# A change to a kernel

A Trainium2 kernel in raw Bass. Each change is traced through the code before it is run; then its result is given, and at the end why.

## The inputs

From the reference program:

~~~python
D_MODEL = 1024
BATCH = 1
SEQ = 512
DEPTH = 1
N_BRANCH = 4
BRANCH_WIDTH = D_MODEL // 4
HEAD_DIM = 64
N_HEADS_SB = BRANCH_WIDTH // HEAD_DIM
N_HEADS_FOX = BRANCH_WIDTH // HEAD_DIM
D_CONV_A = BRANCH_WIDTH
D_SB = N_HEADS_SB * HEAD_DIM
D_FOX = N_HEADS_FOX * HEAD_DIM
D_CONF = BRANCH_WIDTH
CONV_A_WIDTH = 3
CONF_WIDTH = 31
Q_BLOCK = 128
D_IN_PROJ = 3 * D_CONV_A + 3 * D_SB + 3 * D_FOX + N_HEADS_FOX + 2 * D_CONF
N_GROUPS = 4
EXPERTS_PER_GROUP = 8
N_EXPERTS = N_GROUPS * EXPERTS_PER_GROUP
TOP_K_IN_GROUP = 2
D_EXPERT = D_MODEL // 4
EPS = 1e-6
kernel_name = "hybrid_gated_mixers_hmoe"
_drawn_inputs = setup_inputs
def setup_inputs(seed: int = 0) -> dict:
    key = jax.random.key(seed)
    ks = jax.random.split(key, 24)
    f32 = jnp.float32
    def nrm(k, shape, fan_in):
        return jax.random.normal(k, shape, f32) * (fan_in ** -0.5)
    def gain(k, shape):
        return 1.0 + 0.02 * jax.random.normal(k, shape, f32)
    def small(k, shape):
        return 0.02 * jax.random.normal(k, shape, f32)
    return {
        "x": jax.random.normal(ks[0], (BATCH, SEQ, D_MODEL), f32),
        "mix_norm_g": gain(ks[1], (DEPTH, D_MODEL)),
        "w_in": nrm(ks[2], (DEPTH, D_MODEL, D_IN_PROJ), D_MODEL),
        "b_forget": jax.random.uniform(ks[3], (DEPTH, N_HEADS_FOX), f32, 1.0, 5.0),
        "conv_a_w": nrm(ks[4], (DEPTH, CONV_A_WIDTH, D_CONV_A), CONV_A_WIDTH),
        "conf_dw_w": nrm(ks[5], (DEPTH, CONF_WIDTH, D_CONF), CONF_WIDTH),
        "conf_dw_b": small(ks[6], (DEPTH, D_CONF)),
        "conf_ln_g": gain(ks[7], (DEPTH, D_CONF)),
        "conf_ln_b": small(ks[8], (DEPTH, D_CONF)),
        "w_branch": nrm(ks[9], (DEPTH, N_BRANCH, BRANCH_WIDTH, D_MODEL), BRANCH_WIDTH),
        "w_gate": nrm(ks[10], (DEPTH, N_BRANCH, D_MODEL, D_MODEL), D_MODEL),
        "b_gate": small(ks[11], (DEPTH, N_BRANCH, D_MODEL)),
        "w_out": nrm(ks[12], (DEPTH, D_MODEL, D_MODEL), D_MODEL),
        "ffn_norm_g": gain(ks[13], (DEPTH, D_MODEL)),
        "w_router_group": nrm(ks[14], (DEPTH, D_MODEL, N_GROUPS), D_MODEL),
        "w_router_expert": nrm(ks[15], (DEPTH, D_MODEL, N_GROUPS, EXPERTS_PER_GROUP), D_MODEL),
        "w_expert_gate": nrm(ks[16], (DEPTH, N_EXPERTS, D_MODEL, D_EXPERT), D_MODEL),
        "w_expert_up": nrm(ks[17], (DEPTH, N_EXPERTS, D_MODEL, D_EXPERT), D_MODEL),
        "w_expert_down": nrm(ks[18], (DEPTH, N_EXPERTS, D_EXPERT, D_MODEL), D_EXPERT),
        "final_norm_g": gain(ks[19], (D_MODEL,)),
    }
def setup_inputs(seed=0):
    import zlib
    import numpy as np
    out = dict(_drawn_inputs(seed))
    spreads = {}
    factors = {'conf_dw_b': 2.875,
     'conf_ln_g': 4.015,
     'conf_ln_b': 11.432,
     'b_gate': 5.959,
     'final_norm_g': 7.978,
     'ffn_norm_g': 3.2}
    for name, (base, spread) in spreads.items():
        noise = np.random.default_rng([zlib.crc32(name.encode()), seed]).standard_normal(out[name].shape)
        drawn = base * np.exp(spread * noise) if base else spread * noise
        out[name] = __import__('jax').numpy.asarray(drawn.astype(out[name].dtype))
    for name, factor in factors.items():
        out[name] = (out[name] * factor).astype(out[name].dtype)
    return out
~~~

## The kernel

This version passes the check below. Parts that the changes do not touch are left out, as marked.

~~~python
from contextlib import ExitStack
import numpy as np
import concourse.bass as bass
from concourse import mybir
from concourse.alu_op_type import AluOpType as ALU
ACT = mybir.ActivationFunctionType
AX = mybir.AxisListType
F32 = mybir.dt.float32
F32R = mybir.dt.float32r
BF16 = mybir.dt.bfloat16
I32 = mybir.dt.int32
class Steps:
# ... lines 13 to 18 left out
    def done(self, n=None):
        self.eng.wait_ge(self.sem, self.n if n is None else n)
    def link(self, ins):
        self.mark(ins)
        self.done()
def hybrid_trunk(nc, x, mix_norm_g, w_in, b_forget, conv_a_w, conf_dw_w, conf_dw_b, conf_ln_g,
                 conf_ln_b, w_branch, w_gate, b_gate, w_out, ffn_norm_g, w_router_group,
                 w_router_expert, w_expert_gate, w_expert_up, w_expert_down, final_norm_g, out):
    P = 128
    T, D = x.shape[1], x.shape[2]
    NT = T // P
    KC = D // P
# ... lines 31 to 35 left out
    NE = w_expert_gate.shape[1]
    NG = w_router_group.shape[2]
    EG = NE // NG
    FE = w_expert_gate.shape[3]
    CA_W, CF_W = conv_a_w.shape[1], conf_dw_w.shape[1]
# ... lines 41 to 49 left out
    UC = 256
# ... lines 51 to 54 left out
    CG = D // UC
# ... lines 56 to 60 left out
    out_v = out[0].rearrange("(t p) d -> t p d", p=P)
# ... lines 62 to 71 left out
    main = ExitStack()
    with main:
        def region():
            return ExitStack()
        def sb(ctx, name, shape, dt=F32):
            return ctx.enter_context(nc.sbuf_tensor(name, [P] + list(shape), dt))
        def sem(name):
            return main.enter_context(nc.semaphore(name))
        ident = sb(main, "ident", [P])
# ... lines 81 to 89 left out
        stat = sb(main, "stat", [3, NT])
        NROW = CA_W + CF_W + 3
        ch = sb(main, "ch", [BJ, NROW])
        bg = sb(main, "bg", [NB * KC])
        bf = sb(main, "bf", [NH])
        expert_i = sb(main, "expert_i", [NE])
        from_last = sb(main, "from_last", [NE])
        val = sb(main, "val", [NT, 2], I32)
        pos = sb(main, "pos", [NT, 2], I32)
        cw = sb(main, "cw", [2, NT])
# ... lines 100 to 106 stand in the diff
        fv = sb(short, "fv", [NT, BW])
        ab = sb(short, "ab", [BJ, T])
        cu = sb(short, "cu", [BJ, CF_W - 1 + T])
# ... lines 110 to 139 left out
        xh = sb(mix, "xh", [KC, T], F32R)
# ... lines 141 to 154 left out
        a2.close()
        a3 = region()
        hsum = sb(a3, "hsum", [KC, T])
        a3.close()
        mix.close()
        reach.close()
# ... lines 161 to 173 stand in the diff
        re = sb(moe, "re", [4, NT, NE])
        ro = sb(moe, "ro", [2, NT, NE])
        rs = sb(moe, "rs", [14, NT])
        rposf = sb(moe, "rposf", [NT, 2])
        rmask = sb(moe, "rmask", [NT, NE], BF16)
# ... lines 179 to 185 stand in the diff
        hid = sb(moe, "hid", [FE])
        hidh = sb(moe, "hidh", [FE // P, P], F32R)
# ... lines 188 to 193 stand in the diff
            "pool_step act_step dve_step consts small_in tabs_ready x0 x1 x2s x3 sq_done root xn_ready "
            "xt_psum xt_hi xt_ready raw0 raw1 br0 br1 hi_ready split_ready unit_used "
            "tabs_psum free_p0 free_p1 "
            "ln_in ln_mean ln_cent ln_sq ln_var ln_root ln_norm ln_act y_ready ff_abs ff_ln ff_ready "
            "fbc_ready dc_psum dc_out dq_psum dq_out "
            "z_psum sp_ln sp_max sp_mask acc_done w_exp w_mask o_hi o_split wv_done "
# ... lines 200 to 214 stand in the diff
            n = UNIT_OF[name]
            eng.wait_ge(proj_free[n % 2], 2 * (n // 2 + 1))
        STEPS = NH * NT
# ... lines 218 to 221 left out
            return n // NT, n % NT, (n % NT + 1) * P
        def head_rows(h):
            per = P // HD
# ... lines 225 to 230 stand in the diff
            for t in range(NT):
                sp_e.dma_start(xt[:, t, :], x_v[t]).then_inc(x_in[t], 16)
                if t == 0:
                    sp_e.dma_start(gmix[:, :], mix_norm_g.to_broadcast([P, D])).then_inc(S["g_in"], 16)
# ... lines 235 to 247 left out
            sp_e.wait_ge(S["consts"], 1)
            sp_e.dma_start(slot_dram.rearrange("(p a) o -> p (a o)", p=P), fill[:, :, :].rearrange("p t e -> p (t e)")).then_inc(S["tab_init"], 16)
            with sp_e.Fori(0, NB) as g:
                for cg in range(CG):
                    s = (GATE0 + cg) % 2
                    sp_e.wait_ge(S["split_ready"], g * CG + GATE0 + cg - 1)
# ... lines 254 to 257 left out
            for t in range(NT):
                sp_e.dma_start(x2[:, t, :], x_v[t]).then_inc(S["x2_in"], 16)
            for cg in range(CG):
                load_unit(OUT0 + cg, w_out_v[:, :, cg * UC:(cg + 1) * UC])
            sp_e.wait_ge(S["h_split"], KC // 2)
            sp_e.dma_start(gffn[:, :], ffn_norm_g.to_broadcast([P, D])).then_inc(S["g_in"], 16)
            def load_expert(w, k, e, slot):
                sp_e.wait_ge(S["e_split"], 2 * w + 2)
# ... lines 266 to 273 stand in the diff
            sp_e.dma_start(gfin[:, :], final_norm_g.rearrange("(o d) -> o d", o=1).to_broadcast([P, D])).then_inc(S["g_in"], 16)
            for t in range(NT):
                sp_e.wait_ge(S["xn2_ready"], t + 1)
# ... lines 277 to 308 stand in the diff
            st = Steps(pool, S["pool_step"])
            def select(t, cols, op, fill_v, base, step, mult, view=None):
                ap = t[:, 0:cols] if view is None else view
                return pool.affine_select(out=ap, in_=ap, compare_op=op, fill=fill_v, base=base,
                                          pattern=[[step, cols]], channel_multiplier=mult)
            for t, v in ((ident, 0.0), (causal, 1.0), (neg_tri, -1.0), (neg_one, -1.0), (avg, 1.0 / BW),
# ... lines 315 to 330 left out
            pool.sem_inc(S["consts"], 1)
# ... lines 332 to 338 left out
                    pool.wait_ge(S["sp_max"], n + 1)
                    select(None, P, ALU.is_gt, 0.0, 0, 1, -1, view=sp[:, h % 2, kt, q0:q0 + P]).then_inc(S["sp_mask"], 1)
# ... lines 341 to 347 stand in the diff
            pool.wait_ge(S["pos_ready"], 1)
            for t in range(NT):
                for j in range(2):
                    pool.indirect_dma_start(out=slot_dram[:, :], out_offset=bass.IndirectOffsetOnAxis(ap=pos[:, t, j:j + 1], axis=0),
                                            in_=val[:, t, j:j + 1], in_offset=None, bounds_check=NE * T - 1,
                                            oob_is_err=False).then_inc(S["tab_w"], 16)
            pool.wait_ge(S["xn_out"], 16 * NT)
            pool.wait_ge(S["idx_ready"], 1)
            st.done()
            pool.sem_inc(S["ye_free"], 2)
            last_token = pool.to_reg(T - 1)
            last_row = pool.to_reg(2 * T - 1)
# ... lines 360 to 366 stand in the diff
                pool.indirect_dma_start(out=xg[:, s, :], out_offset=None, in_=xn_dram[:, :],
                                        in_offset=bass.IndirectOffsetOnAxis(ap=gather_i[:, s, :], axis=0),
                                        bounds_check=last_token, oob_is_err=False).then_inc(g_full[s], 16)
            def scatter(E, q):
                s = q % 2
                pool.wait_ge(S["y_out"], E * 2 + 4)
                pool.wait_ge(S["consts"], 1)
                pool.tensor_copy(scatter_i[:, s, :], slots_f[:, bass.ds(E, 1)]).then_inc(S["scatter_col"], 1)
                pool.wait_ge(S["scatter_col"], E + 1)
                turn()
                pool.indirect_dma_start(out=y_dram[:, :], out_offset=bass.IndirectOffsetOnAxis(ap=scatter_i[:, s, :], axis=0),
                                        in_=ye[:, s, :], in_offset=None, bounds_check=last_row,
                                        oob_is_err=False).then_inc(scattered[s], 16)
# ... lines 380 to 397 stand in the diff
            with pool.Fori(0, LOOPS - 1) as i:
                four(0, i)
            four(0, LOOPS - 1, last=True)
            most = pool.value_load(flag[0:1, 0:1], min_val=0, max_val=T)
            with pool.If(most > P):
                with pool.Fori(1, NT) as c:
# ... lines 404 to 408 left out
        def _(act):
            st = Steps(act, S["act_step"])
            act.wait_ge(S["consts"], 1)
            for t in range(NT):
# ... lines 413 to 415 left out
                act.activation(junk[:, :], xt[:, t, :], ACT.Square, accum_out=stat[:, 0, t:t + 1]).then_inc(S["sq_done"], 1)
            act.wait_ge(S["sq_done"], NT)
            act.activation(stat[:, 1, :], stat[:, 0, :], ACT.Sqrt, bias=eps[:, 0:1], scale=1.0 / D).then_inc(S["root"], 1)
            for c in range(KC):
                act.wait_ge(S["xt_psum"], c + 1)
                act.activation(xh[:, c, :], bank[c % 4][:, :], ACT.Copy).then_inc(S["xt_hi"], 1)
            def split_hi(u, n):
                s = u % 2
                act.wait_ge(raw_full[s], 16 * (u // 2 + 1))
                if u >= OUT0 + 2:
                    act.wait_ge(S["out_ps"], 2 * (u - OUT0 - 1))
                elif 2 <= u < NP:
                    act.wait_ge(S["unit_used"], u - 1)
                act.activation(wh[:, s, 0:n], raw[:, s, 0:n], ACT.Copy).then_inc(S["hi_ready"], 1)
            for u in range(2):
                split_hi(u, KC * PROJ[u][2])
            for u, (name, _, cols) in enumerate(PROJ):
# ... lines 433 to 435 left out
                if name in ("u", "ax", "ab", "sk", "fk"):
                    dst = {"u": cu[:, :, CF_W - 1:], "ax": axb, "ab": ab, "sk": k_s, "fk": k_f}[name]
                    for j in range(BJ):
                        act.activation(dst[:, j, :], pair[j][:, :], ACT.Copy).then_inc(free, 1)
# ... lines 440 to 442 left out
                elif name in ("sq", "fq"):
                    for j in range(BJ):
                        act.activation({"sq": q_s, "fq": q_f}[name][:, j, :], pair[j][:, :], ACT.Copy, scale=SCALE).then_inc(free, 1)
                elif name == "sv":
                    for j in range(2):
                        act.activation(sv[:, 2 * j:2 * j + 2, :], pair[j][:, :].rearrange("p (t n) -> p t n", t=2), ACT.Copy).then_inc(free, 1)
                elif name == "fv":
                    for t in range(NT):
                        act.activation(fv[:, t, :], bank[4 + t][:, 0:BW], ACT.Copy).then_inc(free, 1)
                if u + 2 < NP:
                    split_hi(u + 2, KC * PROJ[u + 2][2])
            for j in range(BJ):
                act.wait_ge(S["ln_cent"], j + 1)
                act.activation(axb[:, j, :], sg[:, j, :], ACT.Square).then_inc(S["ln_sq"], 1)
# ... lines 457 to 459 left out
            for j in range(BJ):
                act.wait_ge(S["ln_norm"], j + 1)
                act.activation(axb[:, j, :], sg[:, j, :], ACT.Silu, bias=ch[:, j, lnb:lnb + 1], scale=ch[:, j, lng:lng + 1]).then_inc(S["ln_act"], 1)
# ... lines 463 to 465 left out
            for n in range(STEPS + 4):
# ... lines 467 to 482 left out
                if n >= 4 and n % NT == NT - 1:
# ... lines 484 to 486 left out
                    act.activation(yh[r:r + HD, 1, j, :], bank[4 + h % 2][r:r + HD, :], ACT.Copy).then_inc(S["o_hi"], 1)
            for h in range(NH):
# ... lines 489 to 491 left out
                act.activation(dcum[:, h, :], bank[6 + h % 2][:, :], ACT.Copy).then_inc(S["dc_out"], 1)
            for n in range(STEPS + 3):
                if n < STEPS:
                    h, qt, m = fox_step(n)
                    act.wait_ge(S["l_bias"], n + 1)
                    act.activation(lg[:, n % 2, 0:m], lg[:, n % 2, 0:m], ACT.Exp, bias=small[:, n % 2, 2:3],
                                   accum_out=small[:, n % 2, 3:4]).then_inc(S["l_exp"], 1)
                if 1 <= n < STEPS + 1:
# ... lines 500 to 503 left out
                    act.activation(pt[:, 0:qt + 1, qt * P:(qt + 1) * P], bank[6 + (n - 1) % 2][:, 0:m].rearrange("p (k q) -> p k q", q=P),
                                   ACT.Copy).then_inc(S["pt_out"], 1)
                if n >= NT and n % NT == 2:
# ... lines 507 to 509 left out
                    act.activation(yh[r:r + HD, 2, j, :], bank[4 + h % 2][r:r + HD, :], ACT.Copy).then_inc(S["fo_hi"], 1)
# ... lines 511 to 517 left out
            def gate_hi(g, cg):
                s = (GATE0 + cg) % 2
                act.wait_ge(raw_full[s], (g * (CG // 2) + (GATE0 + cg) // 2 + 1) * 16)
                act.wait_ge(br_full[s], (g * (CG // 2) + cg // 2 + 1) * 16)
                act.wait_ge(S["br_ps"], g * (2 * CG) + 2 * cg + BR0 - 2)
                act.activation(wh[:, s, :], raw[:, s, :], ACT.Copy).then_inc(S["hi_ready"], 1)
# ... lines 524 to 532 left out
            for c in range(0, KC, 2):
                act.wait_ge(S["h_add"], KC * NB)
                act.activation(xh[:, c:c + 2, :], hsum[:, c:c + 2, :], ACT.Copy).then_inc(S["h_hi"], 1)
            for cg in range(CG):
                split_hi(OUT0 + cg, KC * UC)
            act.wait_ge(S["x2_ready"], 2 * CG)
            for t in range(NT):
                act.activation(xn2[:, t, :], x2[:, t, :], ACT.Square, accum_out=stat[:, 0, t:t + 1]).then_inc(S["sq2"], 1)
            act.wait_ge(S["sq2"], NT)
            act.activation(stat[:, 1, :], stat[:, 0, :], ACT.Sqrt, bias=eps[:, 0:1], scale=1.0 / D).then_inc(S["root2"], 1)
            for c in range(0, KC, 2):
                act.wait_ge(S["xt2_ps"], c + 1)
                act.activation(xt2[:, c, :], bank[4 + c % 4][:, :], ACT.Copy).then_inc(S["xt2_a"], 1)
            act.wait_ge(S["lg_d"], 1)
# ... lines 547 to 591 stand in the diff
            start_pass(0)
            with act.Fori(0, LOOPS - 1) as i:
                four(0, i)
            four(0, LOOPS - 1, last=True)
            most = act.value_load(flag[0:1, 0:1], min_val=0, max_val=T)
            with act.If(most > P):
                with act.Fori(1, NT) as c:
                    start_pass(c)
                    with act.Fori(0, LOOPS - 1) as i:
# ... lines 601 to 609 stand in the diff
        def _(dve):
            st = Steps(dve, S["dve_step"])
            def stt(out_, a, s, b, o0, o1):
                return dve.scalar_tensor_tensor(out=out_, in0=a, scalar=s, in1=b, op0=o0, op1=o1)
            def lo(dst, src, hi):
                return dve.tensor_tensor(dst, src, hi.bitcast(F32), ALU.subtract)
            def head_lo(name, g, h):
                j, r = head_rows(h)
                dve.wait_ge(S[f"{name}_hi"], h + 1)
                lo(yl[r:r + HD, g, j, :], bank[4 + h % 2][r:r + HD, :], yh[r:r + HD, g, j, :]).then_inc(S[f"{name}_split"], 1)
            def residual(cg):
                if cg == 0:
                    dve.wait_ge(S["x2_in"], 16 * NT)
                for b in range(2):
                    dve.wait_ge(S["out_ps"], 2 * cg + b + 1)
                    cols = slice(cg * UC, (cg + 1) * UC)
                    dve.tensor_tensor(x2[:, 2 * b:2 * b + 2, cols], x2[:, 2 * b:2 * b + 2, cols],
                                      bank[2 * (cg % 2) + b][:, :].rearrange("p (t n) -> p t n", t=2), ALU.add).then_inc(S["x2_ready"], 1)
            dve.wait_ge(S["root"], 1)
            st.link(dve.reciprocal(stat[:, 2, :], stat[:, 1, :]))
            dve.wait_ge(S["g_in"], 16)
            for t in range(NT):
                stt(xt[:, t, :], xt[:, t, :], stat[:, 2, t:t + 1], gmix[:, :], ALU.mult, ALU.mult).then_inc(S["xn_ready"], 1)
            for c in range(KC):
                dve.wait_ge(S["xt_hi"], c + 1)
                lo(xl[:, c, :], bank[c % 4][:, :], xh[:, c, :]).then_inc(S["xt_ready"], 1)
# ... lines 636 to 639 left out
            def split_lo(u, n):
                s = u % 2
                dve.wait_ge(S["hi_ready"], u + 1)
                lo(wl[:, s, 0:n], raw[:, s, 0:n], wh[:, s, 0:n]).then_inc(S["split_ready"], 1)
# ... lines 644 to 658 left out
            for u, (name, _, cols) in enumerate(PROJ):
# ... lines 660 to 666 left out
                if name == "ac":
                    evacuated(dve, "ax")
                    dve.wait_ge(S["unit_used"], u + 1)
                    for j in range(BJ):
                        dve.tensor_tensor(ca[:, j, CA_W - 1:], axb[:, j, :], pair[j][:, :], ALU.mult).then_inc(proj_free[u % 2], 1)
# ... lines 672 to 701 left out
            for j in range(BJ):
                dve.tensor_tensor(sg[:, j, :], sg[:, j, :], ab[:, 1, :], ALU.mult).then_inc(S["ln_norm"], 1)
# ... lines 704 to 708 left out
            stt(ff[:, 3, :, :], ff[:, 0, :, :], 0.0, ff[:, 2, :, :], ALU.min, ALU.subtract).then_inc(S["ff_ready"], 1)
            for n in range(STEPS):
# ... lines 711 to 714 left out
                stt(sp[:, h % 2, kt, q0:], bank[n % 4][:, q0:], 0.0, tmp[:, n % 2, q0:], ALU.max, ALU.add).then_inc(S["sp_max"], 1)
# ... lines 716 to 727 left out
            dve.sem_inc(S["dq_out"], 1)
            dve.wait_ge(S["dc_out"], NH)
            for n in range(STEPS + 1):
                if n < STEPS:
# ... lines 732 to 738 left out
                    dve.sem_inc(S["l_max"], 1)
                    st.link(dve.tensor_tensor(sm[:, 1:2], sm[:, 0:1], dq[:, qt, h:h + 1], ALU.add))
                    dve.tensor_tensor(sm[:, 2:3], dq[:, qt, h:h + 1], sm[:, 1:2], ALU.subtract).then_inc(S["l_bias"], 1)
                if n >= 1:
# ... lines 743 to 746 left out
                    dve.tensor_scalar(lg[:, (n - 1) % 2, 0:m], lg[:, (n - 1) % 2, 0:m], sm[:, 4:5], None, ALU.mult).then_inc(S["l_norm"], 1)
# ... lines 748 to 750 left out
            def gate_lo(g, cg):
                s = (GATE0 + cg) % 2
                dve.wait_ge(S["hi_ready"], g * CG + GATE0 + cg + 1)
                lo(wl[:, s, :], raw[:, s, :], wh[:, s, :]).then_inc(S["split_ready"], 1)
            def gate_sum(g, cg):
                for m in range(2):
# ... lines 757 to 759 left out
                    dve.tensor_tensor(gp[:, m, :], gs[:, m, :], bank[2 + m][:, :], ALU.mult).then_inc(S["gate_free"], 1)
                    dve.wait_ge(S["gate_free"], d + 3)
                    dve.tensor_tensor(hsum[:, 2 * cg + m, :], hsum[:, 2 * cg + m, :], gp[:, m, :], ALU.add).then_inc(S["h_add"], 1)
            dve.wait_ge(S["h_zero"], 1)
            dve.sem_inc(S["gate_free"], 2)
            with dve.Fori(0, NB) as g:
                for cg in range(CG):
                    gate_lo(g, cg)
                    if cg >= 1:
                        gate_sum(g, cg - 1)
                gate_sum(g, CG - 1)
# ... lines 771 to 777 stand in the diff
                    residual(cg - 1)
            residual(CG - 1)
            dve.wait_ge(S["root2"], 1)
            st.link(dve.reciprocal(stat[:, 2, :], stat[:, 1, :]))
            dve.wait_ge(S["g_in"], 48)
            for t in range(NT):
                stt(xn2[:, t, :], x2[:, t, :], stat[:, 2, t:t + 1], gffn[:, :], ALU.mult, ALU.mult).then_inc(S["xn2_ready"], 1)
            for c in range(1, KC, 2):
                dve.wait_ge(S["xt2_ps"], c + 1)
                dve.tensor_copy(xt2[:, c, :], bank[4 + c % 4][:, :]).then_inc(S["xt2_b"], 1)
            dve.wait_ge(S["lg_ps"], 1)
# ... lines 789 to 807 left out
            dve.tensor_tensor(rmask[:, :, :], ro[:, 0, :, :], ro[:, 1, :, :], ALU.add).then_inc(S["m_ready"], 1)
# ... lines 809 to 817 left out
            st.link(stt(re[:, 0, :, :], bank[1][:, 0:NT * NE].rearrange("p (t e) -> p t e", e=NE), float(NE),
                        expert_i[:, :].unsqueeze(1).to_broadcast([P, NT, NE]), ALU.mult, ALU.add))
            for j in range(2):
                st.link(dve.tensor_tensor(re[:, 1 + j, :, :], re[:, 0, :, :], ro[:, j, :, :], ALU.mult))
                st.link(dve.reduce_sum(rposf[:, :, j:j + 1], re[:, 1 + j, :, :], AX.X))
            st.link(dve.reduce_max(rs[:, 10, 0:1], bank[1][:, NT * NE:(NT + 1) * NE], AX.X))
            st.link(dve.tensor_copy(flag[:, :], rs[:, 10, 0:1]))
# ... lines 825 to 864 stand in the diff
            four(0, LOOPS - 1, last=True)
            most = dve.value_load(flag[0:1, 0:1], min_val=0, max_val=T)
            with dve.If(most > P):
                with dve.Fori(1, NT) as c:
                    start_pass(c)
# ... lines 870 to 884 stand in the diff
                seq = []
                for lh, ll, rh, rlo in pairs:
                    seq += [(lh, rh), (lh, rlo), (ll, rh)]
                for n, (a, b) in enumerate(seq):
                    last = nc.tensor.matmul(dst, a, b, start=start and n == 0, stop=stop and n == len(seq) - 1)
                return last
            pe.wait_ge(S["consts"], 1)
# ... lines 892 to 903 left out
            nc.tensor.transpose(bank[7][:, P:P + NB * KC], gb_rows[0:NB * KC, :], ident[0:NB * KC, 0:NB * KC]).then_inc(S["tabs_psum"], 1)
            pe.wait_ge(S["tabs_ready"], 1)
            for u, (name, _, cols) in enumerate(PROJ):
# ... lines 907 to 914 left out
                wv = [w[:, s, 0:KC * cols].rearrange("p (c n) -> p c n", c=KC) for w in (wh, wl)]
                if name in ("sv", "fv"):
                    for t in range(NT):
                        tok = slice(t * P, (t + 1) * P)
                        dst = bank[4 + 2 * s + t // 2][:, (t % 2) * UC:(t % 2) * UC + cols] if name == "sv" else bank[4 + t][:, 0:cols]
# ... lines 920 to 1008 left out
            pe.sem_inc(S["br_ps"], BR0)
            with pe.Fori(0, NB) as g:
                for cg in range(CG):
                    s = (GATE0 + cg) % 2
                    pe.wait_ge(S["split_ready"], g * CG + GATE0 + cg + 1)
# ... lines 1014 to 1026 left out
            for cg in range(CG):
# ... lines 1028 to 1032 left out
                wv = [w[:, s, 0:KC * UC].rearrange("p (c n) -> p c n", c=KC) for w in (wh, wl)]
                for t in range(NT):
# ... lines 1035 to 1037 left out
                    if t % 2:
                        last.then_inc(S["out_ps"], 1)
            pe.sem_inc(S["e_used"], HS)
# ... lines 1041 to 1054 left out
            pe.wait_ge(S["x2_ready"], 2 * CG)
            NR = NG + NE
            for t in range(NT):
                for c in range(KC):
                    last = nc.tensor.matmul(bank[0][:, t * NR:(t + 1) * NR], xt2[:, c, t * P:(t + 1) * P], wr[:, c, :], start=c == 0, stop=c == KC - 1)
            last.then_inc(S["lg_ps"], 1)
            pe.wait_ge(S["m_ready"], 1)
            for t in range(NT):
                for t2 in range(t + 1):
                    nc.tensor.matmul(bank[1][:, t * NE:(t + 1) * NE], strictb[:, :] if t2 == t else oneb[:, :], rmask[:, t2, :], start=t2 == 0, stop=t2 == t)
            for t in range(NT):
# ... lines 1066 to 1115 stand in the diff
            four(0, LOOPS - 1, last=True)
            most = pe.value_load(flag[0:1, 0:1], min_val=0, max_val=T)
            with pe.If(most > P):
                with pe.Fori(1, NT) as c:
                    start_pass(c)
                    with pe.Fori(0, LOOPS - 1) as i:
# ... lines 1122 to 1140 left out
~~~

## The check

Each version is built for the chip and then run in the instruction-level simulator with its race detector on. The run must end, and the outputs must be finite and agree with the reference within bounds. A version can fail by a data race, a semaphore race, a deadlock, NaN or inf, wrong values, a read of memory that it has not written, or a refusal by the build. The simulator fills memory that was never written with NaN and refuses most reads of bytes that still belong to an earlier tile.

## Change 1, to the kernel above

~~~diff
--- before.py
+++ after.py
@@ -100,7 +100,7 @@
         slots = sb(main, "slots", [NT, NE], I32)
         toks = sb(main, "toks", [NT, NE], I32)
         flag = sb(main, "flag", [1], I32)
-        gather_i = sb(main, "gather_i", [2, 1], I32)
+        gather_i = sb(main, "gather_i", [4, 1], I32)
         scatter_i = sb(main, "scatter_i", [2, 1], I32)
         short = region()
         sv = sb(short, "sv", [NT, BW])
@@ -161,13 +161,17 @@
         short.close()
         moe = region()
         x2 = sb(moe, "x2", [NT, D])
-        RS = 4
+        RS = 6
         HS = 8
         HU = KC * FE // 2
+        gffn = sb(moe, "gffn", [D])
         eraw = sb(moe, "eraw", [RS, 2 * HU])
-        gffn = sb(moe, "gffn", [D])
         xn2 = sb(moe, "xn2", [NT, D])
-        xt2 = sb(moe, "xt2", [KC, T])
+        routing = region()
+        xt2 = sb(routing, "xt2", [KC, T])
+        routing.close()
+        XG = 4
+        xg = sb(moe, "xg", [XG, D])
         wr = sb(moe, "wr", [KC, NG + NE])
         rl = sb(moe, "rl", [NT, NG + NE])
         rg = sb(moe, "rg", [6, NT, NG])
@@ -179,7 +183,6 @@
         gfin = sb(moe, "gfin", [D])
         ewh = sb(moe, "ewh", [HS, HU], F32R)
         ewl = sb(moe, "ewl", [HS, HU], F32R)
-        xg = sb(moe, "xg", [2, D])
         xgh = sb(moe, "xgh", [KC, P], F32R)
         xgl = sb(moe, "xgl", [KC, P], F32R)
         act_g = sb(moe, "act_g", [FE])
@@ -188,6 +191,7 @@
         hidl = sb(moe, "hidl", [FE // P, P], F32R)
         ye = sb(moe, "ye", [2, D])
         moe.close()
+        yt = eraw[:, :, :].rearrange("p s n -> p (s n)")[:, 0:2 * NT * D].rearrange("p (t j n) -> p t j n", t=NT, j=2)
         fill = slots
         bank = [main.enter_context(nc.psum_tensor(f"bank{i}", [P, T], F32)) for i in range(8)]
         S = {name: sem(name) for name in (
@@ -200,15 +204,15 @@
             "l_psum l_max l_bias l_exp l_norm pt_psum pt_out fo_psum fo_hi fo_split "
             "h_zero gate_ps br_ps gate_free gate_mul h_add h_hi h_split out_ps x2_in x2_ready "
             "g_in wr_in sq2 root2 xn2_ready xn_out xt2_ps xt2_a xt2_b lg_ps lg_act lg_d lg_e m_ready rank_ps "
-            "pos_ready tab_init tab_w tab_r idx_ready turns gather_col scatter_col gf0 gf1 xt_ps xe_h xe_l silu hid_r "
-            "ht_ps ht_h ht_l y_out ye_free sc0 sc1 er0 er1 er2 er3 e_hi e_split e_used "
-            "yp0 yp1 comb sq3 root3 fin out_done").split()}
+            "pos_ready tab_init tab_w tab_r idx_ready turns gather_col scatter_col gf0 gf1 gf2 gf3 xt_ps xe_h xe_l silu hid_r "
+            "ht_ps ht_h ht_l y_out ye_free sc0 sc1 er0 er1 er2 er3 er4 er5 e_hi e_split e_used "
+            "yp0 yp1 yp2 yp3 comb sq3 root3 fin out_done").split()}
         x_in = [S["x0"], S["x1"], S["x2s"], S["x3"]]
         raw_full, br_full = [S["raw0"], S["raw1"]], [S["br0"], S["br1"]]
         proj_free = [S["free_p0"], S["free_p1"]]
-        eraw_full = [S["er0"], S["er1"], S["er2"], S["er3"]]
-        g_full, scattered = [S["gf0"], S["gf1"]], [S["sc0"], S["sc1"]]
-        y_in = [S["yp0"], S["yp1"]]
+        eraw_full = [S[f"er{n}"] for n in range(RS)]
+        g_full, scattered = [S[f"gf{n}"] for n in range(XG)], [S["sc0"], S["sc1"]]
+        y_in = [S[f"yp{n}"] for n in range(NT)]
         N_SMALL = 16 * 6
         UNIT_OF = {name: n for n, (name, _, _) in enumerate(PROJ)}
         def evacuated(eng, name):
@@ -225,6 +229,9 @@
             return h // per, (h % per) * HD
         BR0 = 4
         LOOPS = NE // 4
+        SC = 2 * RS
+        HPE = 6
+        UPE = 3
         block = main.enter_context(nc.Block())
         @block.sync
         def _(sp_e):
@@ -266,8 +273,24 @@
                 src = (eg_v, eu_v, ed_v)[k]
                 view = src[bass.ds(e, 1)].rearrange("o p n -> (o p) n") if not isinstance(e, int) else src[e]
                 sp_e.dma_start(eraw[:, slot, :], view).then_inc(eraw_full[slot], 16)
-            for k in range(3):
+            def load_step(c, i, q, k):
+                w = 2 + UPE * q + k
+                load_expert(c * (UPE * NE) + i * (4 * UPE) + w, k, i * 4 + q + (k < 2), w % RS)
+            def load_last(c):
+                q = 3
+                w = 2 + UPE * q
+                load_expert(c * (UPE * NE) + (LOOPS - 1) * (4 * UPE) + w, 2, NE - 1, w % RS)
+            def load_four(c, i, skip=0, last=False):
+                for n in range(skip, 4 * UPE):
+                    if not (last and n >= 3 * UPE):
+                        load_step(c, i, n // UPE, n % UPE)
+                if last:
+                    load_last(c)
+            for k in range(2):
                 load_expert(k, k, 0, k)
+            AHEAD = 4
+            for n in range(AHEAD - 2):
+                load_step(0, 0, n // UPE, n % UPE)
             sp_e.wait_ge(S["out_ps"], 2 * CG)
             sp_e.dma_start(wr[:, :, 0:NG], w_router_group[0].rearrange("(p c) n -> p c n", c=KC)).then_inc(S["wr_in"], 16)
             sp_e.dma_start(wr[:, :, NG:], w_router_expert[0].rearrange("(p c) g n -> p c (g n)", c=KC)).then_inc(S["wr_in"], 16)
@@ -277,32 +300,29 @@
                 sp_e.dma_start(xn_dram[t * P:(t + 1) * P, :], xn2[:, t, :]).then_inc(S["xn_out"], 16)
             sp_e.wait_ge(S["tab_w"], 16 * 2 * NT)
             sp_e.dma_start(slots[:, :, :], slot_dram.rearrange("(t p e) o -> p t (e o)", p=P, e=NE)).then_inc(S["tab_r"], 16)
-            def load_four(base, i, skip=0):
-                for n in range(skip, 12):
-                    load_expert(base * 3 * NE + i * 12 + n, n % 3, i * 4 + n // 3, n % RS)
-            load_four(0, 0, 3)
-            with sp_e.Fori(1, LOOPS) as i:
+            load_four(0, 0, AHEAD - 2)
+            with sp_e.Fori(1, LOOPS - 1) as i:
                 load_four(0, i)
+            load_four(0, LOOPS - 1, last=True)
             most = sp_e.value_load(flag[0:1, 0:1], min_val=0, max_val=T)
             sp_e.wait_ge(S["idx_ready"], 1)
             with sp_e.If(most > P):
                 with sp_e.Fori(1, NT) as c:
-                    with sp_e.Fori(0, LOOPS) as i:
+                    for k in range(2):
+                        load_expert(c * (UPE * NE) + k, k, 0, k)
+                    with sp_e.Fori(0, LOOPS - 1) as i:
                         load_four(c, i)
+                    load_four(c, LOOPS - 1, last=True)
                 for s in range(2):
                     sp_e.wait_ge(scattered[s], 16 * NE // 2 * NT)
             for s in range(2):
                 sp_e.wait_ge(scattered[s], 16 * NE // 2)
             y_v = y_dram.rearrange("(t p j) d -> t p j d", p=P, j=2)
             for t in range(NT):
-                if t >= 2:
-                    sp_e.wait_ge(S["out_done"], 16 * (t - 1))
-                sp_e.dma_start(xn2[:, 2 * (t % 2):2 * (t % 2) + 2, :], y_v[t]).then_inc(y_in[t % 2], 16)
-                if t >= 1:
-                    sp_e.wait_ge(S["fin"], t)
-                    sp_e.dma_start(out_v[t - 1], xn2[:, 2 * ((t - 1) % 2), :]).then_inc(S["out_done"], 16)
-            sp_e.wait_ge(S["fin"], NT)
-            sp_e.dma_start(out_v[NT - 1], xn2[:, 2 * ((NT - 1) % 2), :]).then_inc(S["out_done"], 16)
+                sp_e.dma_start(yt[:, t, :, :], y_v[t]).then_inc(y_in[t], 16)
+            for t in range(NT):
+                sp_e.wait_ge(S["fin"], t + 1)
+                sp_e.dma_start(out_v[t], yt[:, t, 0, :]).then_inc(S["out_done"], 16)
             sp_e.wait_ge(S["out_done"], 16 * NT)
         @block.gpsimd
         def _(pool):
@@ -341,7 +361,7 @@
             pool.wait_ge(S["wv_done"], STEPS)
             pool.wait_ge(S["l_psum"], STEPS)
             pool.memset(hsum[:, :, :], 0.0).then_inc(S["h_zero"], 1)
-            pool.wait_ge(S["out_ps"], 2 * CG)
+            pool.wait_ge(S["lg_ps"], 1)
             pool.memset(xg[:, :, :], 0.0).then_inc(S["pool_step"], 1)
             st.n += 1
             pool.wait_ge(S["tab_init"], 16)
@@ -360,7 +380,7 @@
             def turn():
                 pool.sem_inc(S["turns"], 1)
             def gather(E, q):
-                s = q % 2
+                s = q % XG
                 pool.tensor_copy(gather_i[:, s, :], toks_f[:, bass.ds(E, 1)]).then_inc(S["gather_col"], 1)
                 pool.wait_ge(S["gather_col"], E + 1)
                 turn()
@@ -380,18 +400,17 @@
             toks_f = toks[:, :, :].rearrange("p t e -> p (t e)")
             slots_f = slots[:, :, :].rearrange("p t e -> p (t e)")
             def start_pass(c):
-                for q in range(2):
+                for q in range(3):
                     if not isinstance(c, int):
-                        pool.wait_ge(S["xt_ps"], c * (2 * NE) - 2 * (1 - q))
-                        pool.wait_ge(S["consts"], 1)
+                        pool.wait_ge(S["xt_ps"], c * (2 * NE))
                     gather(c * NE + q, q)
             def four(c, i, last=False):
                 for q in range(4):
                     E = c * NE + i * 4 + q
+                    if not (last and q >= 1):
+                        pool.wait_ge(S["xt_ps"], E * 2 + 2)
+                        gather(E + 3, q + 3)
                     scatter(E, q)
-                    if not (last and q >= 2):
-                        pool.wait_ge(S["xt_ps"], E * 2 + 2)
-                        gather(E + 2, q)
                     pool.wait_ge(scattered[q % 2], (c * (NE // 2) + i * 2 + q // 2 + 1) * 16)
                     pool.sem_inc(S["ye_free"], 1)
             start_pass(0)
@@ -547,45 +566,49 @@
             act.activation(rg[:, 3, :, :], rg[:, 2, :, :], ACT.Exp).then_inc(S["lg_act"], 1)
             act.wait_ge(S["lg_e"], 1)
             act.activation(rs[:, 5, :], rs[:, 4, :], ACT.Exp).then_inc(S["lg_act"], 1)
-            def half_hi(h, slot, k, w, raw_slot):
-                act.wait_ge(eraw_full[raw_slot], w)
-                act.wait_ge(S["e_used"], h + 1)
-                act.activation(ewh[:, slot, :], eraw[:, raw_slot, k * HU:(k + 1) * HU], ACT.Copy).then_inc(S["e_hi"], 1)
-            def x_hi(E, b):
-                act.wait_ge(S["xt_ps"], E * 2 + b + 1)
-                act.activation(xgh[:, 4 * b:4 * b + 4, :], bank[b][:, :].rearrange("p (c s) -> p c s", s=P), ACT.Copy).then_inc(S["xe_h"], 1)
-            def hi_of(c, i, n):
+            def half_hi(c, i, n):
                 unit = n // 2
-                half_hi(c * (6 * NE) + i * 24 + n, n % HS, n % 2,
-                        (c * (3 * NE // RS) + i * (12 // RS) + unit // RS + 1) * 16, unit % RS)
+                act.wait_ge(eraw_full[unit % RS], (c * (UPE * NE // RS) + i * (4 * UPE // RS) + unit // RS + 1) * 16)
+                act.wait_ge(S["e_used"], c * (HPE * NE) + i * (4 * HPE) + n + 1)
+                act.activation(ewh[:, n % HS, :], eraw[:, unit % RS, n % 2 * HU:(n % 2 + 1) * HU], ACT.Copy).then_inc(S["e_hi"], 1)
+            def x_hi(c, i, q):
+                E = c * NE + i * 4 + q
+                for b in range(2):
+                    act.wait_ge(S["xt_ps"], E * 2 + b + 1)
+                    if q:
+                        done = HPE * (q - 2) + 8 if q > 1 else 4
+                        act.wait_ge(S["e_used"], c * (HPE * NE) + i * (4 * HPE) + (done + HS))
+                    act.activation(xgh[:, 4 * b:4 * b + 4, :], bank[b][:, :].rearrange("p (c s) -> p c s", s=P), ACT.Copy).then_inc(S["xe_h"], 1)
             def start_pass(c):
-                for n in range(6):
-                    hi_of(c, 0, n)
-                x_hi(c * NE, 0)
-                x_hi(c * NE, 1)
+                for n in range(4):
+                    half_hi(c, 0, n)
+                x_hi(c, 0, 0)
+                for n in range(4, 8):
+                    half_hi(c, 0, n)
+                x_hi(c, 0, 1)
+                for n in range(8, 10):
+                    half_hi(c, 0, n)
             def four(c, i, last=False):
                 for q in range(4):
                     E = c * NE + i * 4 + q
-                    ahead = not (last and q == 3)
-                    n = 6 * (q + 1)
-                    if ahead:
-                        hi_of(c, i, n)
-                        hi_of(c, i, n + 1)
-                    act.wait_ge(S["e_used"], c * (6 * NE) + i * 24 + 6 * q + HS + 2)
-                    act.activation(act_g[:, :], bank[2][:, 0:FE], ACT.Silu).then_inc(S["silu"], 1)
-                    if ahead:
-                        hi_of(c, i, n + 2)
-                        hi_of(c, i, n + 3)
-                        x_hi(E + 1, 0)
+                    n = 4 + HPE * (q + 1)
+                    halves = range(n, n + (HPE if not last or q < 2 else 2 if q == 2 else 0))
+                    act.wait_ge(S["e_used"], c * (HPE * NE) + i * (4 * HPE) + (HPE * q + 4 + HS))
+                    act.activation(act_g[:, :], bank[2 + q % 2][:, 0:FE], ACT.Silu).then_inc(S["silu"], 1)
+                    for k in halves[0:2]:
+                        half_hi(c, i, k)
                     act.wait_ge(S["ht_ps"], E + 1)
                     act.activation(hidh[:, :, :], bank[4][:, 0:FE].rearrange("p (m s) -> p m s", s=P), ACT.Copy).then_inc(S["ht_h"], 1)
-                    if ahead:
-                        x_hi(E + 1, 1)
-                        hi_of(c, i, n + 4)
-                        hi_of(c, i, n + 5)
+                    for k in halves[2:4]:
+                        half_hi(c, i, k)
+                    if not (last and q >= 2):
+                        x_hi(c, i, q + 2)
+                    for k in halves[4:6]:
+                        half_hi(c, i, k)
                     s = q % 2
                     act.wait_ge(S["ye_free"], E + 1)
-                    act.wait_ge(S["e_used"], c * (6 * NE) + i * 24 + 6 * q + HS + 6)
+                    done = HPE * (q + 1) + 4 if not (last and q == 3) else HPE * (q + 1)
+                    act.wait_ge(S["e_used"], c * (HPE * NE) + i * (4 * HPE) + (done + HS))
                     for b in range(2):
                         act.activation(ye[:, s, b * T:(b + 1) * T], bank[5 + b][:, :], ACT.Copy).then_inc(S["y_out"], 1)
             act.sem_inc(S["y_out"], 2)
@@ -601,9 +624,8 @@
                         four(c, i)
                     four(c, LOOPS - 1, last=True)
             for t in range(NT):
-                b = xn2[:, 2 * (t % 2), :]
                 act.wait_ge(S["comb"], t + 1)
-                act.activation(b, x2[:, t, :], ACT.Square, accum_out=stat[:, 0, t:t + 1]).then_inc(S["sq3"], 1)
+                act.activation(yt[:, t, 0, :], x2[:, t, :], ACT.Square, accum_out=stat[:, 0, t:t + 1]).then_inc(S["sq3"], 1)
                 act.wait_ge(S["sq3"], t + 1)
                 act.activation(stat[:, 1, t:t + 1], stat[:, 0, t:t + 1], ACT.Sqrt, bias=eps[:, 0:1], scale=1.0 / D).then_inc(S["root3"], 1)
         @block.vector
@@ -771,7 +793,7 @@
             for c in range(0, KC, 2):
                 dve.wait_ge(S["h_hi"], c // 2 + 1)
                 lo(xl[:, c:c + 2, :], hsum[:, c:c + 2, :], xh[:, c:c + 2, :]).then_inc(S["h_split"], 1)
-            dve.sem_inc(S["e_split"], HS)
+            dve.sem_inc(S["e_split"], SC)
             for cg in range(CG):
                 split_lo(OUT0 + cg, KC * UC)
                 if cg >= 1:
@@ -825,40 +847,40 @@
             dve.tensor_copy(pos[:, :, :], rposf[:, :, :]).then_inc(S["pos_ready"], 1)
             dve.wait_ge(S["tab_r"], 16)
             dve.tensor_scalar(toks[:, :, :], slots[:, :, :], 1, None, ALU.arith_shift_right).then_inc(S["idx_ready"], 1)
-            def lo_of(c, i, n):
-                h = c * (6 * NE) + i * 24 + n
+            def half_lo(c, i, n):
                 unit = n // 2
-                dve.wait_ge(S["e_hi"], h + 1)
+                dve.wait_ge(S["e_hi"], c * (HPE * NE) + i * (4 * HPE) + n + 1)
                 lo(ewl[:, n % HS, :], eraw[:, unit % RS, (n % 2) * HU:(n % 2 + 1) * HU], ewh[:, n % HS, :]).then_inc(S["e_split"], 1)
-            def x_lo(E, b):
-                dve.wait_ge(S["xe_h"], E * 2 + b + 1)
-                lo(xgl[:, 4 * b:4 * b + 4, :], bank[b][:, :].rearrange("p (c s) -> p c s", s=P), xgh[:, 4 * b:4 * b + 4, :]).then_inc(S["xe_l"], 1)
+            def x_lo(E):
+                for b in range(2):
+                    dve.wait_ge(S["xe_h"], E * 2 + b + 1)
+                    lo(xgl[:, 4 * b:4 * b + 4, :], bank[b][:, :].rearrange("p (c s) -> p c s", s=P), xgh[:, 4 * b:4 * b + 4, :]).then_inc(S["xe_l"], 1)
             def start_pass(c):
-                for n in range(6):
-                    lo_of(c, 0, n)
-                x_lo(c * NE, 0)
-                x_lo(c * NE, 1)
+                for n in range(4):
+                    half_lo(c, 0, n)
+                x_lo(c * NE)
+                for n in range(4, 8):
+                    half_lo(c, 0, n)
+                x_lo(c * NE + 1)
+                for n in range(8, 10):
+                    half_lo(c, 0, n)
             def four(c, i, last=False):
                 for q in range(4):
                     E = c * NE + i * 4 + q
-                    ahead = not (last and q == 3)
-                    n = 6 * (q + 1)
-                    if ahead:
-                        lo_of(c, i, n)
-                        lo_of(c, i, n + 1)
-                        lo_of(c, i, n + 2)
-                        lo_of(c, i, n + 3)
+                    n = 4 + HPE * (q + 1)
+                    halves = range(n, n + (HPE if not last or q < 2 else 2 if q == 2 else 0))
                     dve.wait_ge(S["silu"], E + 1)
-                    dve.wait_ge(S["e_used"], c * (6 * NE) + i * 24 + 6 * q + HS + 4)
-                    dve.tensor_tensor(hid[:, :], act_g[:, :], bank[3][:, 0:FE], ALU.mult).then_inc(S["hid_r"], 1)
-                    if ahead:
-                        x_lo(E + 1, 0)
+                    dve.tensor_tensor(hid[:, :], act_g[:, :], bank[2 + q % 2][:, FE:2 * FE], ALU.mult).then_inc(S["hid_r"], 1)
+                    for k in halves[0:2]:
+                        half_lo(c, i, k)
                     dve.wait_ge(S["ht_h"], E + 1)
                     lo(hidl[:, :, :], bank[4][:, 0:FE].rearrange("p (m s) -> p m s", s=P), hidh[:, :, :]).then_inc(S["ht_l"], 1)
-                    if ahead:
-                        x_lo(E + 1, 1)
-                        lo_of(c, i, n + 4)
-                        lo_of(c, i, n + 5)
+                    for k in halves[2:4]:
+                        half_lo(c, i, k)
+                    if not (last and q >= 2):
+                        x_lo(E + 2)
+                    for k in halves[4:6]:
+                        half_lo(c, i, k)
             start_pass(0)
             with dve.Fori(0, LOOPS - 1) as i:
                 four(0, i)
@@ -870,15 +892,17 @@
                     with dve.Fori(0, LOOPS - 1) as i:
                         four(c, i)
                     four(c, LOOPS - 1, last=True)
-            for t in range(NT):
-                y0, y1 = xn2[:, 2 * (t % 2), :], xn2[:, 2 * (t % 2) + 1, :]
-                dve.wait_ge(y_in[t % 2], 16 * (t // 2 + 1))
-                st.link(stt(x2[:, t, :], y0, cw[:, 0, t:t + 1], x2[:, t, :], ALU.mult, ALU.add))
-                stt(x2[:, t, :], y1, cw[:, 1, t:t + 1], x2[:, t, :], ALU.mult, ALU.add).then_inc(S["comb"], 1)
-                dve.wait_ge(S["root3"], t + 1)
-                st.link(dve.reciprocal(stat[:, 2, t:t + 1], stat[:, 1, t:t + 1]))
-                dve.wait_ge(S["g_in"], 48)
-                stt(y0, x2[:, t, :], stat[:, 2, t:t + 1], gfin[:, :], ALU.mult, ALU.mult).then_inc(S["fin"], 1)
+            dve.wait_ge(S["g_in"], 48)
+            for t in range(NT + 1):
+                if t < NT:
+                    dve.wait_ge(y_in[t], 16)
+                    st.link(stt(x2[:, t, :], yt[:, t, 0, :], cw[:, 0, t:t + 1], x2[:, t, :], ALU.mult, ALU.add))
+                    stt(x2[:, t, :], yt[:, t, 1, :], cw[:, 1, t:t + 1], x2[:, t, :], ALU.mult, ALU.add).then_inc(S["comb"], 1)
+                if t >= 1:
+                    u = t - 1
+                    dve.wait_ge(S["root3"], t)
+                    st.link(dve.reciprocal(stat[:, 2, u:u + 1], stat[:, 1, u:u + 1]))
+                    stt(yt[:, u, 0, :], x2[:, u, :], stat[:, 2, u:u + 1], gfin[:, :], ALU.mult, ALU.mult).then_inc(S["fin"], 1)
         @block.tensor
         def _(pe):
             def passes(dst, pairs, start=True, stop=True):
@@ -1066,50 +1090,53 @@
                 last = nc.tensor.matmul(bank[1][:, NT * NE:(NT + 1) * NE], oneb[:, :], rmask[:, t, :], start=t == 0, stop=t == NT - 1)
             last.then_inc(S["rank_ps"], 1)
             pe.wait_ge(S["idx_ready"], 1)
-            def x_transposes(q, gathered, b):
-                if b == 0:
-                    pe.wait_ge(g_full[q % 2], gathered)
-                for c in range(4 * b, 4 * b + 4):
-                    last = nc.tensor.transpose(bank[b][:, (c % 4) * P:(c % 4 + 1) * P],
-                                               xg[:, q % 2, :].rearrange("p (n c) -> p c n", c=KC)[:, c, :], ident[:, :])
-                last.then_inc(S["xt_ps"], 1)
+            def x_transposes(c, i, q):
+                pe.wait_ge(g_full[q % XG], (c * (NE // XG) + i * (4 // XG) + q // XG + 1) * 16)
+                for k in range(KC):
+                    last = nc.tensor.transpose(bank[k // 4][:, (k % 4) * P:(k % 4 + 1) * P],
+                                               xg[:, q % XG, :].rearrange("p (n c) -> p c n", c=KC)[:, k, :], ident[:, :])
+                    if k % 4 == 3:
+                        last.then_inc(S["xt_ps"], 1)
+            def product(c, i, n, q, col):
+                for half in range(2):
+                    pe.wait_ge(S["e_split"], c * (HPE * NE) + i * (4 * HPE) + (n + half + SC + 1))
+                    wv = [w[:, (n + half) % HS, :].rearrange("p (c f) -> p c f", f=FE) for w in (ewh, ewl)]
+                    passes(bank[2 + q % 2][:, col:col + FE],
+                           [(xgh[:, 4 * half + k, :], xgl[:, 4 * half + k, :], wv[0][:, k, :], wv[1][:, k, :]) for k in range(4)],
+                           start=half == 0, stop=half == 1).then_inc(S["e_used"], 1)
             def start_pass(c):
-                for b in range(2):
-                    x_transposes(0, (c * (NE // 2) + 1) * 16, b)
-            def used(ins):
-                ins.then_inc(S["e_used"], 1)
+                x_transposes(c, 0, 0)
+                pe.wait_ge(S["xe_l"], c * (2 * NE) + 2)
+                if not isinstance(c, int):
+                    pe.wait_ge(S["hid_r"], c * NE)
+                product(c, 0, 0, 0, 0)
+                product(c, 0, 2, 0, FE)
+                x_transposes(c, 0, 1)
             def four(c, i, last=False):
                 for q in range(4):
                     E = c * NE + i * 4 + q
-                    h0 = c * (6 * NE) + i * 24 + 6 * q + HS
-                    pe.wait_ge(S["xe_l"], E * 2 + 2)
-                    for m, dst in ((0, bank[2]), (1, bank[3])):
-                        for half in range(2):
-                            n = 6 * q + 2 * m + half
-                            pe.wait_ge(S["e_split"], h0 + 2 * m + half + 1)
-                            wv = [w[:, n % HS, :].rearrange("p (c f) -> p c f", f=FE) for w in (ewh, ewl)]
-                            ins = passes(dst[:, 0:FE], [(xgh[:, 4 * half + k, :], xgl[:, 4 * half + k, :], wv[0][:, k, :], wv[1][:, k, :])
-                                                        for k in range(4)], start=half == 0, stop=half == 1)
-                            used(ins)
+                    n = 4 + HPE * q
                     ahead = not (last and q == 3)
-                    nxt = (c * (NE // 2) + i * 2 + (q + 1) // 2 + 1) * 16
                     if ahead:
-                        x_transposes(q + 1, nxt, 0)
+                        pe.wait_ge(S["xe_l"], E * 2 + 4)
+                        product(c, i, n, q + 1, 0)
                     pe.wait_ge(S["hid_r"], E + 1)
                     for m in range(FE // P):
                         ins = nc.tensor.transpose(bank[4][:, m * P:(m + 1) * P], hid[:, :].rearrange("p (n m) -> p m n", m=FE // P)[:, m, :], ident[:, :])
                     ins.then_inc(S["ht_ps"], 1)
                     if ahead:
-                        x_transposes(q + 1, nxt, 1)
+                        product(c, i, n + 2, q + 1, FE)
+                    if not (last and q >= 2):
+                        x_transposes(c, i, q + 2)
                     pe.wait_ge(S["ht_l"], E + 1)
                     pe.wait_ge(S["y_out"], E * 2 + 2)
+                    d = n + 4 if ahead else n
                     for m in range(FE // P):
-                        n = 6 * q + 4 + m
-                        pe.wait_ge(S["e_split"], h0 + 4 + m + 1)
+                        pe.wait_ge(S["e_split"], c * (HPE * NE) + i * (4 * HPE) + (d + m + SC + 1))
                         for b in range(2):
-                            ins = passes(bank[5 + b][:, :], [(hidh[:, m, :], hidl[:, m, :], ewh[:, n % HS, b * T:(b + 1) * T],
-                                                              ewl[:, n % HS, b * T:(b + 1) * T])], start=m == 0, stop=m == FE // P - 1)
-                        used(ins)
+                            ins = passes(bank[5 + b][:, :], [(hidh[:, m, :], hidl[:, m, :], ewh[:, (d + m) % HS, b * T:(b + 1) * T],
+                                                              ewl[:, (d + m) % HS, b * T:(b + 1) * T])], start=m == 0, stop=m == FE // P - 1)
+                        ins.then_inc(S["e_used"], 1)
             start_pass(0)
             with pe.Fori(0, LOOPS - 1) as i:
                 four(0, i)
~~~

### Trace

Step 1, the hunks in order.
- `gather_i` grows from 2 to 4 columns.
- `RS` goes 4 to 6, `gffn` moves before `eraw`, `xt2` goes into a closed region, and `xg` (4 slots) takes its place.
- The old `xg` is removed. `yt` becomes a view over `eraw`.
- Semaphores gf2, gf3, er4, er5, yp2, yp3 are new, and `SC`=12, `HPE`=6, `UPE`=3 are defined.
- SP: the unit order changes, four units load early, and the tail loads four `yt` pieces.
- Pool: the `xg` memset waits `lg_ps`, gathers run three ahead, and each gather precedes its scatter.
- ACT, DVE, PE: the expert pipeline is skewed, with gate and up sharing bank 2 + q%2. The final norm uses `yt`.

Step 2, unit order. D=1024, so KC=8, FE=256, HU=1024, NE=32, LOOPS=8. SP loads units 0,1 = gate0, up0. `load_step` then gives w=2+3q+k: units 2,3 gate1, up1; 4 down0; 5,6 gate2, up2; 7 down1. The early loop covers n=0,1 (units 2,3), and `load_four(0, 0, AHEAD - 2)` resumes at n=2 (unit 4) and ends at 13. Trip i=1 covers 14 to 25 and i=6 covers 74 to 85. The last trip runs n=0..8, units 86 to 94, then `load_last` gives 84+11=95 with expert 31. That is 96 units, none twice. The largest expert index at i=6 is 28. The local w%6 agrees with the global one because 12 and 96 divide by 6.

Step 3, is an `eraw` slot overwritten early? `load_expert` waits `e_split` >= 2w+2. The base is SC=12, so w=6 needs 14, which is both halves of unit 0 split. Units 0 to 3 need at most 8. The hi read precedes each lo through `e_hi`. For the full counter, `half_hi` at unit 13 waits er1 at (0+2+1)*16=48, the third load of slot 1 (units 1, 7, 13). It matches.

Step 4, early loads against the output projection's buffers. Offsets in moe: x2 0 to 16K, gffn 16 to 20K, eraw from 20K, so slots 0 to 3 occupy 20 to 52K. The old code wrote 16 to 40K (three slots) and 48 to 52K (gffn) at this same point, after `h_split`. The new bytes before `out_ps` are therefore 40 to 48K. Could a live operand lie there? The buffers still in use are xh, xl, wh, wl, raw: xh is 8*512*4=16K, and the weight buffers hold two units of 8*256*4, also 16K. A 16K buffer touching 40 to 48K would also touch 16 to 40K or 48 to 52K. hsum is finished at `h_split`. The exact base is in left-out lines, but size settles it for these buffers.

Step 5, `xg` over `xt2`. Both are 16K at one address. The last readers are the logits matmuls, and `last.then_inc(S["lg_ps"], 1)` follows the final one. Pool waits `lg_ps` before the memset, and PE needs nothing from that memset to reach `lg_ps`. No cycle there. `xn2` and `wr` shift, but their writers come after the output projection (`x2_ready`, `out_ps`).

Step 6, space. Printed moe tensors: 102400 for x2, gffn, eraw, xn2, xg; 5696 for routing; 90112 from gfin to ye. That is 198208 bytes. Against about 208 KiB this leaves about 14,600 for main, whose left-out part prevents a full total. The visible main tensors are about 2.5 KiB. It seems to fit, though it is not provable.

Step 7, half order. ACT and DVE: start 0 to 9; q=0 10 to 15, q=3 28 to 33; in the last trip q=0 10 to 15, q=1 16 to 21, q=2 22,23, q=3 none. PE: 0 to 3 at start, then per q gate n, up n+2, down n+4 with n=4+6q; the last q=3 uses d=22,23. All three sequences agree, so counters can stand for halves. `half_hi` n waits `e_used` >= n+1 with base 8, meaning half n-8 is used. PE waits `e_split` >= n+13, meaning half n is split.

Step 8, xgh and xgl. `x_hi` for expert 1 waits 4+8=12, after expert 0's products. For q'=2 it waits 8+8, after halves 4 to 7; for q'=5 it waits 26+8, after 22 to 25, which are expert 4's gate and up. Right. DVE follows through `xe_h`. PE writes banks 0 and 1 for E+2 after `xe_l` >= 2E+4, so DVE has left them.

Step 9, banks 2 and 3 shared by gate and up. Could the up group's `start` damage gate? The Trainium skill's PSUM page says such a start clears bits over the bank, not data, and gate's group has ended by then. Gate of E+1 writes bank 2+(q+1)%2, last read for E-1, and PE passed `hid_r` >= E one step before. ACT reads cols 0 to 255 after 6q+12; at q=1 that is 18, past both products and down0. DVE's removed `e_used` wait is covered by `silu`. The next write to that bank comes after `hid_r` >= E+1.

Step 10, is there a cycle? Take q=0. PE gate1 needs halves 4,5 and `xe_l` 4; ACT's x_hi(1) needs only 12 and the transposes. Silu needs 12. Halves 10,11 need at most 12, already met. ht needs `hid_r`. Halves 12,13 need 14, gate1. x_hi(2) needs 16 and gather 2, issued at start. Halves 14,15 need 16. The ye copy needs 18, down0, whose halves 8,9 were made at start. Down0 needs `ht_l`, which DVE gives before halves 12. In the last trip q=2 needs 22+8 and q=3 needs 24+8, both equal to the totals. Nothing waits backward.

Step 11, hid, hidh, hidl, act_g. hidh for E is written after `e_used` 6q+12, which includes down of E-1. PE's hid transposes precede that down, and bank 4 is released by `ht_l`.

Step 12, gathers. gather(E+3) goes into slot (q+3)%4, last used by E-1, and waits `xt_ps` >= 2E+2, stronger than 2E. The same wait frees its `gather_i` column, whose DMA PE had awaited. PE at q+2=5 waits gf1 at (i+2)*16; for i=0 that is the second use. The last trip gathers only E=31. Three gathers in flight use distinct semaphores, which the DMA page's warning about shared ones asks for.

Step 13, tail. yt takes 8192 of eraw's 12288 elements. SP loads it after both `scattered` waits at 256, which follow all downs and so all splits. DVE reads yt[t] after `y_in[t]`; the first stt is linked, the second raises `comb`; ACT then overwrites yt[t,0] and waits `sq3`; DVE writes it after `root3` >= u+1. x2's second update is complete by that same chain. SP stores after `fin` t+1. At t=4 only u=3 runs.

Step 14, overflow pass, c=1: SP slot 0 waits 2*96+2=194, DVE reaches 204. PE adds `hid_r` >= 32 and Pool waits `xt_ps` >= 64, both reached. Six more semaphores are modest.

Step 15, weighing. No fault was found. The riskiest new access is the fourth early load into `eraw`, closed by `sp_e.wait_ge(S["h_split"], KC // 2)` with the 16K size argument; next is the memset over `xt2`, closed by `pool.wait_ge(S["lg_ps"], 1)`. What remains is unseen main space and the left-out layout. The forecast is a pass.

Verdict before the run: it passes the check (chance of passing: 86 in 100).

### Result

The version passed the check.

## Why change 1 passed

A near version failed with a data race:

~~~text
RaceCondition: Single-core race (core 0)
WRITE(gffn) without proper synchronization with prior op READ(xh) which is PE instruction #1826, but this WRITE is only synchronized with PE instructions through #1809. The current op is SDMA packets on HWDGE queue of SP (qSPDynamicHW) engines 0,1,2,3,4,5,6,7,8,9,10,11,12,13,14,15 (#64 on engine 0).
Prior Instruction I-5316 :  PE Matmult out=[dt.float32@bank0_set:[[512, 128], [1, 256]]] in=[dt.float32r@wl_set+3840:[[5120, 128], [1, 256]], dt.float32r@xh_set+2560:[[4096, 128], [1, 128]]] start_tensor_calc=False stop_tensor_calc=False tile_size=(128, 128) tile_position=(0, 0) 
[cut]
~~~

From that version to this one:

~~~diff
--- before.py
+++ after.py
@@ -165,6 +165,6 @@
         HS = 8
         HU = KC * FE // 2
+        gffn = sb(moe, "gffn", [D])
         eraw = sb(moe, "eraw", [RS, 2 * HU])
-        gffn = sb(moe, "gffn", [D])
         xn2 = sb(moe, "xn2", [NT, D])
         routing = region()
@@ -576,6 +576,7 @@
                 for b in range(2):
                     act.wait_ge(S["xt_ps"], E * 2 + b + 1)
-                    if not (isinstance(i, int) and i == 0 and q == 0):
-                        act.wait_ge(S["e_used"], c * (HPE * NE) + i * (4 * HPE) + (HPE * (q - 1) - 2 + HS) + (4 if q > 1 or not isinstance(i, int) or i else 6))
+                    if q:
+                        done = HPE * (q - 2) + 8 if q > 1 else 4
+                        act.wait_ge(S["e_used"], c * (HPE * NE) + i * (4 * HPE) + (done + HS))
                     act.activation(xgh[:, 4 * b:4 * b + 4, :], bank[b][:, :].rearrange("p (c s) -> p c s", s=P), ACT.Copy).then_inc(S["xe_h"], 1)
             def start_pass(c):
~~~

The easiest place to break is what SP writes between `sp_e.wait_ge(S["h_split"], KC // 2)` and `sp_e.wait_ge(S["out_ps"], 2 * CG)`. There PE still reads `xh` and `wl` for the output projection, and the moe tensors reuse closed regions.

With `RS = 6`, `eraw` takes 48 KiB. In the near version it precedes `gffn`, so `gffn` lies at moe offset 64 to 68 KiB. The message names exactly that pair: `WRITE(gffn)` against the PE matmult reading `xh`, ordered only through PE #1809 and not #1826.

Here `gffn = sb(moe, "gffn", [D])` comes first, at 16 to 20 KiB. The four early units fill 20 to 52 KiB. The passing kernel already wrote 16 to 40 and 48 to 52 KiB in this window. The 8 KiB between cannot hold a 16 KiB `xh` or a 20 KiB `wl`.

Slots 4 and 5, at 52 to 68 KiB, are first loaded by `load_four(0, 0, AHEAD - 2)`, behind the `out_ps` wait. So placement and `AHEAD = 4` keep it right.

The rule, from the message, is that a write to reused bytes must be ordered after the last read. The rewritten `e_used` wait in `x_hi` gives the same values (12, 16, 34 for q = 1, 2, 5) and has no part.

On a chip. No chip run of this version is shown, and a pass in the simulator leaves that open.

The trace in hindsight. The forecast was right; step 4 decided it.
Step 4 is false in "the weight buffers hold two units of 8*256*4, also 16K": the message prints a `wl` row of 5120 elements, 20480 bytes. The size argument survives, since a larger buffer fits the 8 KiB gap still less.
Step 15 names `sp_e.wait_ge(S["h_split"], KC // 2)` together with the size argument: that wait does not order the load after PE's output-projection reads of `xh`, so for those reads the size argument alone carries the step, by showing that the added bytes lie apart from them.
The trace never said why slots 4 and 5 are safe; the `out_ps` wait closes them.
Steps 4 and 6 rested on left-out lines. The pass settles the space and early-load doubts for the build and simulator. The overflow pass of step 14 is not shown to have run.

To carry over. When a buffer grows in a region that reuses memory, recompute the offsets of every tensor after it, and check each one written early against the operands that another engine is still reading.
